# A change to a kernel

A Trainium2 kernel in raw Bass. Each change is traced through the code before it is run; then its result is given, and at the end why.

## The inputs

From the reference program:

~~~python
D_MODEL = 1024
BATCH = 1
SEQ = 1024
DEPTH = 1
DEC_BATCH = 8
DEC_SEQ = 4
PAST_LEN = 8192
PAGE_SIZE = 128
D_MIX = 2 * D_MODEL
D_SSM = D_MIX // 2
SSM_HEAD_DIM = 64
SSM_HEADS = D_SSM // SSM_HEAD_DIM
SSM_GROUPS = 2
HEADS_PER_GROUP = SSM_HEADS // SSM_GROUPS
SSM_STATE = 128
CONV_K = 4
C_CONV = D_SSM + 2 * SSM_GROUPS * SSM_STATE
SSD_CHUNK = 128
D_SG = D_MIX - D_SSM
SG_CHUNK = 128
SG_HEADS = 8
SG_HEAD_DIM = D_SG // SG_HEADS
IN_COLS = D_SSM + C_CONV + SSM_HEADS + 2 * D_SG
N_EXPERT_GROUPS = 4
EXPERTS_PER_GROUP = 8
N_EXPERTS = N_EXPERT_GROUPS * EXPERTS_PER_GROUP
TOP_K = 2
D_FF_EXPERT = D_MODEL // 2
MOE_BLOCK = 128
EPS = 1e-6
kernel_name = 'hymba_ssd_gmlp_hiermoe_step'
~~~

The reference program's inputs, by name, type and shape:

~~~text
x_prompt: float32 [1, 1024, 1024]
x_sample: float32 [8, 4, 1024]
state_conv: float32 [1, 8, 3, 1536]
state_ssm: float32 [1, 8, 2, 8, 64, 128]
norm_mix_w: float32 [1, 1024]
w_in: float32 [1, 1024, 4624]
conv_w: float32 [1, 4, 1536]
conv_b: float32 [1, 1536]
dt_bias: float32 [1, 16]
a_log: float32 [1, 16]
d_skip: float32 [1, 16]
ssm_norm_w: float32 [1, 1024]
sg_norm_w: float32 [1, 1024]
sg_w: float32 [1, 8, 128, 128]
sg_b: float32 [1, 8, 128]
w_out: float32 [1, 2048, 1024]
norm_ffn_w: float32 [1, 1024]
w_router_group: float32 [1, 1024, 4]
b_router_group: float32 [1, 4]
w_router_expert: float32 [1, 1024, 32]
b_router_expert: float32 [1, 32]
w_gate: float32 [1, 32, 1024, 512]
w_up: float32 [1, 32, 1024, 512]
w_down: float32 [1, 32, 512, 1024]
norm_final_w: float32 [1024]
~~~

## The kernel

This version passes the check below. Parts that the changes do not touch are left out, as marked.

~~~python
import math
from contextlib import ExitStack
import concourse.bass as bass
from concourse import mybir
ALU = mybir.AluOpType
ACT = mybir.ActivationFunctionType
AX = mybir.AxisListType
F32 = mybir.dt.float32
I32 = mybir.dt.int32
U32 = mybir.dt.uint32
F32R = mybir.dt.float32r
P = 128
D = 1024
KT = D // P
SEQ = 1024
DEC_B, DEC_S = 8, 4
TS = DEC_B * DEC_S
T = SEQ + TS
NT = SEQ // P
HEADS, HD, NSTATE, GROUPS = 16, 64, 128, 2
CONV_K = 4
C_CONV = D + 2 * GROUPS * NSTATE
SGH = 8
E, EG, EPG = 32, 4, 8
FF = D // 2
EPS = 1e-6
MAXBLK = -(-2 * T // P) + E
# ... lines 28 to 32 left out
CT_N = 12
N_TILES = 36
Q_Z, Q_V = 12, 20
def wait(eng, sem, value):
    if not (isinstance(value, int) and value <= 0):
        eng.wait_ge(sem, value)
def then_own(eng, ins, sem, value):
    ins.then_inc(sem, 1)
    eng.wait_ge(sem, value)
def rows_of(t):
    return TS if isinstance(t, int) and t == NT else P
def split_product(nc, acc, parts_l, parts_r, start, stop):
    (lh, ll), (rh, rl) = parts_l, parts_r
    nc.tensor.matmul(acc, lh, rh, start=start, stop=False)
    nc.tensor.matmul(acc, lh, rl, start=False, stop=False)
    return nc.tensor.matmul(acc, ll, rh, start=False, stop=stop)
# ... lines 49 to 53 left out
    def after(ins):
        done(ins)
        pool.wait_ge(C["const_made"], made[0])
    def select(t, pattern, base, mult, op=ALU.is_ge, fill=0.0):
        after(nc.gpsimd.affine_select(out=t, in_=t, compare_op=op, fill=fill, base=base, pattern=pattern,
                                      channel_multiplier=mult))
# ... lines 60 to 63 left out
    for name, step, mult, op in (("le", 1, -1, ALU.is_ge), ("lt", 1, -1, ALU.is_gt), ("gt", -1, 1, ALU.is_gt)):
# ... lines 65 to 88 left out
SMALL_AT = 152320
ARENA = 203904
TABLES_AT = 194560
PLACE_AT = SMALL_AT + 20480
GROUP = 3
def front(nc, A, S, C, bank):
    with ExitStack() as ctx:
        def sem(name):
            return ctx.enter_context(nc.semaphore(name))
        at = S["at"]
        used = [SMALL_AT]
        def own(name, shape, dt=F32):
            t = at(name, used[0], shape, dt)
            used[0] += -(-4 * math.prod(shape[1:]) // 32) * 32
            assert used[0] <= ARENA, (name, used[0])
            return t
# ... lines 105 to 145 left out
        tail = own("tail", [P, CT_N, DEC_B + 1, CONV_K - 1])
# ... lines 147 to 158 left out
        def late(name, shape):
            t = at(name, spare[0], shape)
            spare[0] += -(-4 * math.prod(shape[1:]) // 32) * 32
            assert spare[0] <= old_conv_at + 2464, name
            return t
# ... lines 164 to 168 left out
        run, dtk = S["run"], S["dtk"]
# ... lines 170 to 182 left out
        hn = [at("hn0", SMALL_AT, [P, D]), at("hn1", SMALL_AT + 7168, [P, D])]
        junk = at("junk", SMALL_AT + 11264, [P, D])
# ... lines 185 to 198 left out
        zeroed, consts_done = sem("zeroed"), sem("consts_done")
        out_stored = sem("front_out_stored")
# ... lines 201 to 205 left out
        yo_used, yd_used, gated, y_rms, yn_ready = (sem(n) for n in ("yo_used", "yd_used", "gated", "y_rms", "yn_ready"))
# ... lines 207 to 213 left out
        late_loaded = sem("late_loaded")
# ... lines 215 to 224 left out
        tail_stored, dve_own, act_own = sem("tail_stored"), sem("dve_own"), sem("act_own")
# ... lines 226 to 240 left out
        def rows(t):
            return slice(t * P, t * P + rows_of(t))
        block = ctx.enter_context(nc.Block())
        @block.sync
        def _(sp):
            def load_w(q):
                sp.dma_start(w[q % 2][:], A["w_in_tiles"][q]).then_inc(w_loaded[q % 2], 16)
            def load_x(t):
                src = xs if t == NT else xp[rows(t), :]
# ... lines 250 to 439 left out
        def _(pe):
# ... lines 441 to 473 left out
            def turn(q):
# ... lines 475 to 479 left out
                for g in range(3):
# ... lines 481 to 486 left out
                    for s in range(4 if g < 2 else 1):
                        t = 4 * g + s
                        r = rows_of(t)
                        dst = bank[3 + g][:, s * P:(s + 1) * P] if t < NT else bank[5][0:TS, 384:512]
                        last = nc.tensor.transpose(dst, feat[j][:, t * P:t * P + r], C["ident"][:])
# ... lines 492 to 506 left out
                last = nc.tensor.transpose(bank[6][0:r, 32 * t:32 * t + 32], dt_raw[:, rows(t)], C["ident"][0:32, 0:32])
# ... lines 508 to 514 left out
            for q in range(3, Q_V):
# ... lines 516 to 529 left out
                if q == Q_Z + 3:
                    pe.wait_ge(seg_ready, 1)
                    acc = bank[6][0:TS, :].rearrange("p (h l) -> p h l", h=HEADS)
# ... lines 533 to 564 left out
                        last = nc.tensor.transpose(banks[half][:, q * P:q * P + r], y_t[0:r, k * P:(k + 1) * P], C["ident"][0:r, 0:r])
                    last.then_inc(yT_psum, 1)
            for i in range(NT):
# ... lines 568 to 577 left out
                def sums(quarters):
                    for q in quarters:
                        if q >= 2:
                            pe.wait_ge(seg_exp, 4 * i + q)
                        acc = bank[6 + q % 2][:].rearrange("p (h l) -> p h l", h=4)
                        nc.tensor.matmul(acc, gt_r[:], seg_h[:, 4 * q:4 * q + 4, :], start=True, stop=False)
                        nc.tensor.matmul(acc, gt_r[:], seg_l[:, 4 * q:4 * q + 4, :], start=False, stop=True).then_inc(seg_psum, 1)
                def diag(hd):
# ... lines 586 to 668 left out
                        last = nc.tensor.transpose(banks[half][:, q * P:q * P + r], hn[t % 2][0:r, k * P:(k + 1) * P], C["ident"][0:r, 0:r])
# ... lines 670 to 676 left out
            def counts(g):
                pe.wait_ge(assigned, g + 1)
                acc = bank[7][:, 0:E * (GROUP + 1)].rearrange("p (t e) -> p t e", e=E)
# ... lines 680 to 743 left out
                                last = nc.tensor.transpose(bank[6 + c // 4][0:TS, (c % 4) * P:(c % 4 + 1) * P], yoT_s[:, c, :], C["ident"][:])
# ... lines 745 to 773 left out
        def _(act):
            links = [0]
            S["act_own"] = act_own, links
            def after(ins):
                links[0] += 1
                then_own(act, ins, act_own, links[0])
            def norm_stats(t):
# ... lines 781 to 784 left out
                nc.scalar.activation(stat[j][0:r, 1:2], stat[j][0:r, 0:1], ACT.Sqrt, bias=C["eps"][0:r, :],
                                     scale=1.0 / D).then_inc(rms_done, 1)
# ... lines 787 to 1018 left out
        def _(dve):
            for j in range(2):
                nc.vector.memset(raw[j][:, 0:3], 0.0).then_inc(zeroed, 1)
            links = [0]
# ... lines 1023 to 1026 left out
            def after(ins):
                linked(ins)
                dve.wait_ge(dve_own, links[0])
# ... lines 1030 to 1094 left out
            def dt_begin():
                dve.wait_ge(dt_psum, NB3 + 1)
                got = bank[6][:, 0:32 * (NT + 1)].rearrange("p (t c) -> p t c", c=32)
# ... lines 1098 to 1196 left out
            for i in range(NT):
# ... lines 1198 to 1232 left out
                for g in range(GROUPS):
# ... lines 1234 to 1237 left out
                    ins = nc.vector.tensor_tensor(y[:, s], y[:, s], z[:, s], ALU.mult)
# ... lines 1239 to 1265 left out
            def finish_sg(t):
# ... lines 1267 to 1270 left out
                for q in range(2):
                    dve.wait_ge(sv_psum, 2 * t + q + 1)
                    hs = slice(4 * q, 4 * q + 4)
                    got = bank[6 + q][:].rearrange("p (h t) -> p h t", h=4)[:, :, 0:r]
                    if r == P:
                        ins = nc.vector.tensor_tensor(ysgt[:, hs, :], got, sgb[:, hs, :], ALU.add)
                    else:
                        for hh in range(4):
                            seqs = lambda s: s.rearrange("p (b s) -> p b s", s=DEC_S)
                            ins = nc.vector.tensor_tensor(seqs(ysgt[:, 4 * q + hh, 0:TS]), seqs(got[:, hh, :]),
# ... lines 1281 to 1327 left out
            def route(g):
                t0 = GROUP * g
                tiles = slice(t0, t0 + GROUP)
# ... lines 1331 to 1366 left out
            def gates(g):
                tiles = slice(GROUP * g, GROUP * (g + 1))
# ... lines 1369 to 1377 left out
                after(nc.vector.tensor_tensor(S["gate"][:, tiles, :], top, wide(r1[:, 3, :], 2), ALU.mult))
            def count(g):
                tiles = slice(GROUP * g, GROUP * (g + 1))
                dve.wait_ge(count_psum, g + 1)
                wait(dve, counted, g)
                got = bank[7][:, 0:E * (GROUP + 1)].rearrange("p (t e) -> p t e", e=E)
                after(nc.vector.tensor_tensor(S["before"][:, tiles, :], got[:, 0:GROUP, :], run[:].unsqueeze(1).to_broadcast([P, GROUP, E]), ALU.add))
                nc.vector.tensor_tensor(run[:], got[:, GROUP, :], run[:], ALU.add).then_inc(counted, 1)
            def place(g):
                tiles = slice(GROUP * g, GROUP * (g + 1))
                if g == 0:
                    dve.wait_ge(old_stored, 16 * DEC_B)
# ... lines 1390 to 1401 left out
                dve.wait_ge(dve_own, links[0])
# ... lines 1403 to 1421 left out
            for g in range(3):
                for k in range(16):
                    if g == 0:
                        if k == 0:
                            dve.wait_ge(late_loaded, 32)
# ... lines 1427 to 1464 left out
        def _(pool):
# ... lines 1466 to 1468 left out
            def store_turned(q, dst, col):
                j = 0 if q >= Q_V else q % 2
                pool.wait_ge(tr_free, 3 * turn_of(q) + 3)
                pool.dma_start(dst[0:SEQ, col:col + P].rearrange("(t p) c -> p t c", p=P), stage[j][:, 0:NT, :]).then_inc(stage_stored[j], 16)
                pool.dma_start(dst[SEQ:T, col:col + P], stage[j][0:TS, NT, :]).then_inc(stage_stored[j], 16)
            def segs(i):
                pool.wait_ge(seg_psum, 4 * i + 1)
                for seg, part in ((seg_h, dta_h), (seg_l, dta_l)):
                    ins = nc.gpsimd.tensor_tensor(seg[:], C["le"][:].unsqueeze(1).to_broadcast([P, HEADS, P]),
# ... lines 1478 to 1484 left out
            for q in range(Q_V - 1):
# ... lines 1486 to 1493 left out
                if q == Q_Z + 1:
                    pool.wait_ge(consts_done, N_CONSTS)
                    for seg, part in ((seg_hs, dta_h), (seg_ls, dta_l)):
                        ins = nc.gpsimd.tensor_tensor(seg[:], le_s[:].unsqueeze(1).to_broadcast([TS, HEADS, TS]),
# ... lines 1498 to 1512 left out
            for i in range(NT):
# ... lines 1514 to 1523 left out
                wait(pool, gated, i)
# ... lines 1525 to 1546 left out
def experts(nc, A, S, C, bank):
    with ExitStack() as ctx:
        def sb(name, shape, dt=F32):
            return ctx.enter_context(nc.sbuf_tensor(name, shape, dt))
        def sem(name):
            return ctx.enter_context(nc.semaphore(name))
        at = S["at"]
        used = [TABLES_AT]
        def own(name, shape, dt=F32):
            t = at(name, used[0], shape, dt)
            used[0] += -(-4 * math.prod(shape[1:]) // 32) * 32
            assert used[0] <= ARENA, (name, used[0])
            return t
        N_ASG = 2 * (NT + 1)
        over = own("over", [P, E, NT + 1])
        n_blk, blk_end, row0 = own("n_blk", [P, E]), own("blk_end", [P, E]), own("row0", [P, E])
# ... lines 1563 to 1573 stand in the diff
        wgu, wd, wgu_h = (S[n] for n in ("wgu", "wd", "wgu_h"))
        wgu_l = at("wgu_l", 104448, [P, KT, 2, FF], F32R)
# ... lines 1576 to 1584 stand in the diff
        src_ready, dst_ready, xg_loaded = sem("src_ready"), sem("dst_ready"), sem("xg_loaded")
        gu_split, gu_used = sem("gu_split"), sem("gu_used")
        down_high, down_split, down_used = sem("down_high"), sem("down_split"), sem("down_used")
        x_high, h_high = sem("xb_high"), sem("h_high")
        silu_done, hid_ready = sem("silu_done"), sem("hid_ready")
# ... lines 1590 to 1596 stand in the diff
            return eng.value_load(blk_i[0:1, MAXBLK:MAXBLK + 1], min_val=MINBLK - 3, max_val=MAXBLK - 3)
        @block.sync
        def _(sp):
            def expert(i):
                e = sp.value_load(blk_i[0:1, bass.ds(i, 1)], min_val=0, max_val=E - 1)
                return bass.ds(e, 1)
            def load_gate_up(i):
                e = expert(i)
                at = [held(sp, i * 4 + (p - 3)) for p in range(4)]
                for p in range(4):
                    wait(sp, gu_split, at[p])
                    sp.dma_start(wgu[:, 2 * p:2 * p + 2].rearrange("p k n f -> p (k n f)"), A["w_gate_up"][e, p].rearrange("e p f -> p (e f)")).then_inc(gate_up_loaded[p], 16)
            def load_down(i):
                e = expert(i)
                at = [held(sp, i * 4 + (p - 3)) for p in range(4)]
# ... lines 1612 to 1636 stand in the diff
                                    bounds_check=T - 1, oob_is_err=False).then_inc(xg_loaded, 16)
            m = blocks_but_three(pool)
            def gather(i):
                wait(pool, xg_loaded, i * 16)
                then_own(pool, nc.gpsimd.tensor_copy(src[:], of_row[:, 0, bass.ds(i, 1)]), src_ready, i)
                wait(pool, xT_psum, i * 2)
                pool.sem_inc(holder, 1)
                pool.indirect_dma_start(out=xg[:], out_offset=None, in_=S["hn"],
# ... lines 1645 to 1669 stand in the diff
                pe.wait_ge(xg_loaded, i * 16 + 16)
                wait(pe, xT_done, i)
                for half in range(2):
                    for q in range(4):
                        last = nc.tensor.transpose(bank[4 + half][:, q * P:(q + 1) * P], xg[:, (4 * half + q) * P:(4 * half + q + 1) * P],
                                                   C["ident"][:])
                    last.then_inc(xT_psum, 1)
            def gate_up(i):
                wait(pe, hid_ready, i)
                for k in range(KT):
                    if k % 2 == 0:
                        pe.wait_ge(gu_split, i * 4 + (k // 2 + 1))
# ... lines 1682 to 1686 left out
                    if k % 2:
                        last.then_inc(gu_used, 1)
            def turn_hid(i):
                pe.wait_ge(hid_ready, i + 1)
                for f in range(FF // P):
                    last = nc.tensor.transpose(bank[6][:, f * P:(f + 1) * P], hid[:, f * P:(f + 1) * P], C["ident"][:])
                last.then_inc(hT_psum, 1)
            def down(i, first=2, turn_hid_at=None):
                pe.wait_ge(hT_done, i + 1)
                parts = (hT_h, hT_l) if first == 2 else (last_h, last_l)
                wait(pe, y_done, i if first == 2 else 0)
                for f in range(FF // P):
                    if f == turn_hid_at:
                        turn_hid(i + 1)
                    pe.wait_ge(down_split, i * 4 + (f + 1))
# ... lines 1702 to 1704 left out
                                             start=(f == 0), stop=(f == FF // P - 1))
                    last.then_inc(down_used, 1)
            for a in range(N_ASG):
                if a % (2 * GROUP) == 0 and a < 4 * GROUP + 1:
                    pe.wait_ge(placed, 1 if a < 4 * GROUP else 2)
                r = P if a < 2 * NT else TS
# ... lines 1711 to 1717 stand in the diff
            gate_up(0)
            turn_x(1)
            turn_hid(0)
            with pe.Fori(1, m + 1) as i:
                gate_up(i)
                turn_x(i + 1)
                down(i - 1)
                turn_hid(i)
# ... lines 1726 to 1731 stand in the diff
                for p in pieces:
                    act.wait_ge(gate_up_loaded[p], i * 16 + 16)
                    wait(act, gu_used, i * 4 + (p - 3))
                    s = slice(2 * p, 2 * p + 2)
                    nc.scalar.copy(wgu_h[:, s], wgu[:, s]).then_inc(gu_high, 1)
            def high_down(i, pieces=range(4)):
                for p in pieces:
                    act.wait_ge(down_loaded[p], i * 16 + 16)
                    wait(act, down_used, i * 4 + (p - 3))
                    nc.scalar.copy(wd_h[:, p, :], wd[:, p, :]).then_inc(down_high, 1)
            def high_x(i):
                act.wait_ge(xT_psum, i * 2 + 2)
                wait(act, gu_used, i * 4)
                nc.scalar.copy(xh[:], S["banks45"][:].rearrange("p (k t) -> p k t", k=KT)).then_inc(x_high, 1)
            def silu(i):
                act.wait_ge(gu_used, i * 4 + 4)
                wait(act, hid_ready, i)
                nc.scalar.activation(act_g[:], bank[0][:, :], ACT.Silu).then_inc(silu_done, 1)
            def high_hid(i, part=hT_h):
                act.wait_ge(hT_psum, i + 1)
                wait(act, down_used, i * 4 if part is hT_h else 0)
                nc.scalar.copy(part[:], bank[6][:].rearrange("p (k t) -> p k t", k=4)).then_inc(h_high, 1)
            high_x(0)
            m = blocks_but_three(act) + 1
            def block_of(i):
                high_gate_up(i + 1, range(3))
                silu(i)
                high_x(i + 1)
                high_gate_up(i + 1, range(3, 4))
                high_down(i)
                high_hid(i)
            block_of(0)
            with act.Fori(1, m + 1) as i:
                block_of(i)
            silu(m + 1)
# ... lines 1767 to 1772 stand in the diff
            def after(ins):
                links[0] += 1
                then_own(dve, ins, chain, links[0])
            after(nc.vector.tensor_tensor(over[:], S["run"][:].unsqueeze(2).to_broadcast([P, E, NT + 1]),
                                          C["row_step"][:].unsqueeze(1).to_broadcast([P, E, NT + 1]), ALU.is_gt))
            after(nc.vector.tensor_reduce(n_blk[:], over[:], AX.X, ALU.add))
# ... lines 1779 to 1782 left out
            def blocks_of(a0, a1):
# ... lines 1784 to 1788 left out
                nc.vector.tensor_tensor(in_block[:, a0:a1, :], C["column_no"][:, 0:WIDE].unsqueeze(1).to_broadcast([P, n, WIDE]),
                                        of_block[:, a0:a1].unsqueeze(2).to_broadcast([P, n, WIDE]), ALU.is_equal).then_inc(placed, 1)
            def place_last():
# ... lines 1792 to 1796 left out
                tiles = slice(2 * GROUP, 3 * GROUP)
# ... lines 1798 to 1810 left out
            nc.vector.tensor_scalar(blk_i[:, MAXBLK:], blk_end[0:1, E - 1:E], -3.0, None, ALU.add).then_inc(table_ready, 1)
            after(nc.vector.tensor_scalar(ended[:], blk_end[0:MAXBLK, :], C["row_no"][0:MAXBLK, :], None, ALU.is_le))
            after(nc.vector.tensor_reduce(blk_col[:], ended[:], AX.X, ALU.add))
            nc.vector.tensor_scalar(blk_col[:], blk_col[:], float(E - 1), None, ALU.min).then_inc(blk_ready, 1)
            dve.wait_ge(rows_psum, 1)
            signed = of_row_f[:, 1, :]
            after(nc.vector.tensor_copy(signed, bank[0][:, 0:MAXBLK]))
            after(nc.vector.tensor_scalar(of_row_f[:, 2, :], signed, 0.0, float(4 * T), ALU.is_equal, ALU.mult))
            after(nc.vector.scalar_tensor_tensor(out=of_row_f[:, 0, :], in0=signed, scalar=-1.0, in1=signed, op0=ALU.mult, op1=ALU.max))
            after(nc.vector.scalar_tensor_tensor(out=of_row_f[:, 0, :], in0=of_row_f[:, 0, :], scalar=-1.0, in1=of_row_f[:, 2, :],
# ... lines 1821 to 1835 stand in the diff
                for p in pieces:
                    dve.wait_ge(gu_high, i * 4 + (p + 1))
                    s = slice(2 * p, 2 * p + 2)
                    nc.vector.tensor_tensor(wgu_l[:, s], wgu[:, s], wgu_h[:, s].bitcast(F32), ALU.subtract).then_inc(gu_split, 1)
            def low_x(i):
                dve.wait_ge(x_high, i + 1)
                nc.vector.tensor_tensor(xl[:], S["banks45"][:].rearrange("p (k t) -> p k t", k=KT), xh[:].bitcast(F32), ALU.subtract).then_inc(xT_done, 1)
            def low_down(i, pieces=range(4)):
                for p in pieces:
                    dve.wait_ge(down_high, i * 4 + (p + 1))
                    nc.vector.tensor_tensor(wd_l[:, p, :], wd[:, p, :], wd_h[:, p, :].bitcast(F32), ALU.subtract).then_inc(down_split, 1)
            def low_hid(i, parts=(hT_h, hT_l)):
                dve.wait_ge(h_high, i + 1)
                nc.vector.tensor_tensor(parts[1][:], bank[6][:].rearrange("p (k t) -> p k t", k=4), parts[0][:].bitcast(F32),
                                        ALU.subtract).then_inc(hT_done, 1)
# ... lines 1851 to 1854 left out
            def block_of(i, first=False):
                low_gate_up(i + 1, range(3))
                gated(i)
                low_x(i + 1)
                low_gate_up(i + 1, range(3, 4))
                low_down(i)
                if not first:
                    unload_y(i - 1)
                low_hid(i)
# ... lines 1864 to 1991 stand in the diff
        def sb(name, shape, dt=F32):
            return ctx.enter_context(nc.sbuf_tensor(name, shape, dt))
        C = {
            "ident": sb("ident", [P, P]), "eps": sb("eps", [P, 1]), "ones": sb("ones", [P, P]), "le": sb("le", [P, P]),
            "lt": sb("lt", [P, P]), "gt": sb("gt", [P, P]), "same": sb("same", [TS, TS]),
            "repeat": sb("repeat", [DEC_S, TS]),
            "expert_no": sb("expert_no", [P, E]), "row_step": sb("row_step", [P, NT + 1]),
            "row_no": sb("row_no", [P, 1]), "token_no": sb("token_no", [P, NT + 1, 2]), "column_no": sb("column_no", [P, P]),
            "const_made": ctx.enter_context(nc.semaphore("const_made")), "holder": ctx.enter_context(nc.semaphore("holder")),
# ... lines 2001 to 2003 left out
        bank = [pair[b // 2][:, 512 * (b % 2):512 * (b % 2 + 1)] for b in range(8)]
        S["banks23"], S["banks45"] = pair[1], pair[2]
        S["gate"] = sb("gate", [P, NT + 1, 2])
        S["hot"] = sb("hot", [P, NT + 1, 2, E])
        S["before"] = sb("before", [P, NT + 1, E])
        S["run"] = sb("run", [P, E])
# ... lines 2010 to 2012 left out
        def at(name, offset, shape, dt=F32):
            return nc.alloc_sbuf_tensor_at(name, shape, dt, offset=base + offset)
        S["at"] = at
        S["place"] = at("place", PLACE_AT, [P, 2 * (NT + 1), P], F32R)
        S["wgu"], S["wd"] = at("wgu", 0, [P, KT, 2, FF]), at("wd", 32768, [P, FF // P, D])
        S["wgu_h"] = at("wgu_h", 57344, [P, KT, 2, FF], F32R)
        for name, parts in (("gate_up_loaded", 4), ("down_loaded", 4)):
# ... lines 2020 to 2033 stand in the diff
    w = w_in[0]
    z, xbc, u, v = w[:, :COL_X], w[:, COL_X:COL_DT], w[:, COL_U:COL_U + D], w[:, COL_U + D:]
    pairs = [part[:, i * P:(i + 1) * P] for i in range(NT) for part in (v, u)]
    columns = np.concatenate([xbc, z, *pairs], axis=1)
    return {
        "x_prompt": x_prompt, "x_sample": x_sample,
# ... lines 2040 to 2054 left out
def kernel(**inputs):
# ... lines 2056 to 2060 left out
    arrays, A = {}, {}
    for name, a in laid_out(_np, **inputs).items():
        arrays[f"in_{name}"] = _np.ascontiguousarray(a)
        A[name] = nc.dram_tensor(f"in_{name}", a.shape, _mybir.dt.from_np(a.dtype), kind="ExternalInput").ap()
    for name, shape in OUTPUTS.items():
        A[name] = nc.dram_tensor(f"out_{name}", shape, F32, kind="ExternalOutput").ap()
    S = {name: nc.dram_tensor(f"scratch_{name}", shape, F32, kind='Internal').ap() for name, shape in SCRATCH.items()}
    program(nc, A, S)
    r = _run(nc, [arrays], core_ids=[0])
# ... lines 2070 to 2076 stand in the diff
~~~

## The check

Each version is built for the chip and then run in the instruction-level simulator with its race detector on. The run must end, and the outputs must be finite and agree with the reference within bounds. A version can fail by a data race, a semaphore race, a deadlock, NaN or inf, wrong values, a read of memory that it has not written, or a refusal by the build. The simulator fills memory that was never written with NaN and refuses most reads of bytes that still belong to an earlier tile.

## Change 1, to the kernel above

~~~diff
--- before.py
+++ after.py
@@ -1563,11 +1563,21 @@
         ended = own("ended", [MAXBLK, E])
         blk_col = own("blk_col", [MAXBLK, 1])
         blk_i = own("blk_i", [1, MAXBLK + 1], I32)
+        of_expert_at = used[0]
         of_expert, of_block = own("of_expert", [P, N_ASG, E]), own("of_block", [P, N_ASG])
         in_block = own("in_block", [P, N_ASG, WIDE], F32R)
         of_row_f = own("of_row_f", [P, 3, MAXBLK])
-        of_row = own("of_row", [P, 2, MAXBLK], I32)
+        of_row = own("of_row", [P, 3, MAXBLK], I32)
         src, dst = own("src", [P, 1], I32), own("dst", [P, 1], I32)
+        end_at = [of_expert_at]
+        def late(name, shape, dt=F32):
+            t = at(name, end_at[0], shape, dt)
+            end_at[0] += -(-4 * math.prod(shape[1:]) // 32) * 32
+            assert end_at[0] <= of_expert_at + 4 * N_ASG * E, name
+            return t
+        in_last, out_row_f = late("in_last", [P, NT + 1, 2]), late("out_row_f", [P, NT + 1])
+        out_row, late_row = late("out_row", [P, NT + 1], I32), late("late_row", [P, 2, 2], I32)
+        late_gate, st = late("late_gate", [P, 2, 2]), late("st_f", [P, NT + 3, 4])
         act_g, hid, xg = at("act_g", 49152, [P, FF]), at("hid", 51200, [P, FF]), at("xg", 53248, [P, D])
         xh, xl = at("xh_blk", 92160, [P, KT, P], F32R), at("xl_blk", 96256, [P, KT, P], F32R)
         yb = at("yb", 100352, [P, D])
@@ -1576,9 +1586,18 @@
         wd_h, wd_l = at("wd_h", 137216, [P, FF // P, D], F32R), at("wd_l", 153600, [P, FF // P, D], F32R)
         hT_h, hT_l = at("hT_h", 169984, [P, FF // P, P], F32R), at("hT_l", 172032, [P, FF // P, P], F32R)
         last_h, last_l = at("last_h", 92160, [P, FF // P, P], F32R), at("last_l", 96256, [P, FF // P, P], F32R)
+        w_final, h_first = at("w_final", 190464, [P, D]), at("h_first", 174080, [P, FIRST, D])
+        h_rest = at("h_rest", 0, [P, NT + 1 - FIRST, D])
+        yy = [at(f"yy{t}", o, [P, 2, D]) for t, o in enumerate((20480, 57344, 104448, 65536, 112640, 73728, 120832, 81920, 129024))]
+        junk = at("junkf", 169984, [P, D])
+        diag = [at("diag0", 90112, [P, 2, 2, P]), at("diag1", 49152, [P, 2, 2, P])]
+        h = [h_first[:, t, :] if t < FIRST else h_rest[:, t - FIRST, :] for t in range(NT + 1)]
+        h += [wgu[:, KT - 1].rearrange("p n f -> p (n f)"), xg[:]]
+        yy = [y[:] for y in yy] + [wd[:, 0:2, :], wd[:, 2:4, :]]
+        gate = [S["gate"][:, t, :] for t in range(NT + 1)] + [late_gate[:, j, :] for j in range(2)]
         table_ready = sem("table_ready")
         chain, begun = S["dve_own"]
-        blk_ready, blk_psum = sem("blk_ready"), sem("blk_psum")
+        blk_ready = sem("blk_ready")
         placed = sem("placed")
         zeroed, rows_psum, rows_ready = sem("zeroed"), sem("rows_psum"), sem("rows_ready")
         gate_up_loaded, down_loaded, gu_high = S["gate_up_loaded"], S["down_loaded"], S["gu_high"]
@@ -1590,7 +1609,21 @@
         xT_psum, xT_done = sem("xTb_psum"), sem("xTb_done")
         hT_psum, hT_done = sem("hT_psum"), sem("hT_done")
         y_done, y_stored = sem("y_done"), sem("y_stored")
+        loaded = [sem(f"final_loaded{t}") for t in range(NT)]
+        loaded, loaded_at = loaded + [loaded[1]], [48 + 32, 64, 32, 32, 32, 32, 32, 32, 64]
+        late_loaded, out_stored = sem("late_loaded"), sem("out_stored")
+        summed, rms, out_ready = (sem(n) for n in ("summed", "rms", "out_ready"))
+        diag_ready, pe_summed = sem("diag_ready"), sem("pe_summed")
         holder = C["holder"]
+        def live(t):
+            return TS if t == NT else P
+        def psum_of(t, half):
+            return bank[(0, 6, 2, 4)[ON_PE.index(t)] + half][:, :]
+        def is_loaded(eng, t):
+            if t <= NT:
+                eng.wait_ge(loaded[t], loaded_at[t])
+            else:
+                eng.wait_ge(late_loaded, 16 * 5)
         block = ctx.enter_context(nc.Block())
         def blocks_but_three(eng):
             eng.wait_ge(table_ready, 2)
@@ -1612,25 +1645,41 @@
                 for p in range(4):
                     wait(sp, down_split, at[p])
                     sp.dma_start(wd[:, p, :], A["w_down"][e, p * P:(p + 1) * P, :].rearrange("e p d -> p (e d)")).then_inc(down_loaded[p], 16)
+            for t in range(2):
+                rows, n = ((slice(0, SEQ), P), (slice(SEQ, T), TS))[t]
+                tiles = slice(0, NT) if t == 0 else slice(NT, NT + 1)
+                sp.dma_start(S["gates"][rows, :].rearrange("(t p) k -> p t k", p=n), S["gate"][0:n, tiles, :]).then_inc(loaded[0], 16)
             m = blocks_but_three(sp) + 1
             load_gate_up(1)
+            sp.wait_ge(rows_ready, 1)
+            sp.dma_start(w_final[:], A["norm_final_w"][0].partition_broadcast(P)).then_inc(loaded[0], 16)
+            for t in range(FIRST):
+                sp.dma_start(h[t], S["h"][t * P:t * P + P, :]).then_inc(loaded[t], 16)
             with sp.Fori(0, m) as i:
                 load_gate_up(i + 2)
                 load_down(i + 1)
+            def load_h(t):
+                sp.dma_start(h[t][0:live(t), :], S["h"][t * P:t * P + live(t), :]).then_inc(loaded[t], 16)
+            sp.wait_ge(gu_split, m * 4 + 8)
+            sp.sem_inc(holder, 1)
+            load_h(NT)
+            load_h(4)
             load_down(m + 1)
-            sp.dma_start(S["w_final"][:], A["norm_final_w"][0].partition_broadcast(P)).then_inc(S["final_loaded"][0], 16)
-            sp.wait_ge(rows_ready, 1)
-            for j in range(FIRST):
-                sp.dma_start(S["h_final"][:, j, :], S["h"][j * P:(j + 1) * P, :]).then_inc(S["final_loaded"][j], 16)
-            sp.wait_ge(gu_split, m * 4 + 8)
-            for t in range(FIRST, NT + 1):
-                sp.dma_start(S["h_late"][0:rows_of(t), t - FIRST, :], S["h"][t * P:t * P + rows_of(t), :]).then_inc(S["final_loaded"][t], 16)
+            for t in (5, 6, 7):
+                load_h(t)
+            picked = S["picked"].rearrange("(k t) d -> t k d", k=2)
             sp.wait_ge(y_stored, m * 16 + 32)
-            sp.sem_inc(holder, 1)
+            for t in (8, 1, 0, 2, 3, 4, 5, 6, 7):
+                used = 0 if t == 0 else (t + 1) // 2
+                if used:
+                    sp.wait_ge(gu_used, m * 4 + (4 + used))
+                sp.sem_inc(holder, 1)
+                sp.dma_start(yy[t][0:live(t)], picked[t * P:t * P + live(t)]).then_inc(loaded[t], 16)
         @block.gpsimd
         def _(pool):
             nc.gpsimd.memset(xg[:], 0.0).then_inc(zeroed, 1)
-            pool.wait_ge(zeroed, 1)
+            nc.gpsimd.memset(yb[:], 0.0).then_inc(zeroed, 1)
+            pool.wait_ge(zeroed, 2)
             pool.wait_ge(rows_ready, 1)
             pool.indirect_dma_start(out=xg[:], out_offset=None, in_=S["hn"],
                                     in_offset=bass.IndirectOffsetOnAxis(ap=of_row[:, 0, 0:1], axis=0),
@@ -1645,25 +1694,75 @@
                                         in_offset=bass.IndirectOffsetOnAxis(ap=src[:], axis=0),
                                         bounds_check=T - 1, oob_is_err=False).then_inc(xg_loaded, 16)
             def scatter(i):
-                wait(pool, y_stored, i * 16)
-                then_own(pool, nc.gpsimd.tensor_copy(dst[:], of_row[:, 1, bass.ds(i, 1)]), dst_ready, i + 1)
+                pool.wait_ge(y_stored, i * 16 + 32)
+                pool.sem_inc(holder, 1)
+                then_own(pool, nc.gpsimd.tensor_copy(dst[:], of_row[:, 1, bass.ds(i, 1)]), dst_ready, i + 3)
                 pool.wait_ge(y_done, i + 1)
                 pool.sem_inc(holder, 1)
                 pool.indirect_dma_start(out=S["picked"], out_offset=bass.IndirectOffsetOnAxis(ap=dst[:], axis=0),
                                         in_=yb[:], in_offset=None, bounds_check=2 * T - 1, oob_is_err=False).then_inc(y_stored, 16)
             gather(1)
+            for j in range(2):
+                if j:
+                    pool.wait_ge(y_stored, 16)
+                then_own(pool, nc.gpsimd.tensor_copy(dst[:], of_row[:, 1, bass.ds(m + (1 + j), 1)]), dst_ready, j + 1)
+                pool.indirect_dma_start(out=S["picked"], out_offset=bass.IndirectOffsetOnAxis(ap=dst[:], axis=0),
+                                        in_=yb[:], in_offset=None, bounds_check=2 * T - 1, oob_is_err=False).then_inc(y_stored, 16)
             gather(2)
             with pool.Fori(1, m + 1) as i:
                 gather(i + 2)
                 scatter(i - 1)
             scatter(m)
+            last = m + 2
+            pool.wait_ge(rows_ready, 2)
+            then_own(pool, nc.gpsimd.memset(late_gate[:], 0.0), zeroed, 3)
+            for j in range(2):
+                nc.gpsimd.tensor_copy(late_row[:, j, 0:1], of_row[:, 0, bass.ds(m + (1 + j), 1)]).then_inc(zeroed, 1)
+                nc.gpsimd.tensor_copy(late_row[:, j, 1:2], of_row[:, 2, bass.ds(m + (1 + j), 1)]).then_inc(zeroed, 1)
+            pool.wait_ge(zeroed, 7)
+            is_loaded(pool, 0)
+            def late_gather(j, out, table, k=0, into=late_loaded):
+                pool.indirect_dma_start(out=out, out_offset=None, in_=table,
+                                        in_offset=bass.IndirectOffsetOnAxis(ap=late_row[:, j, k:k + 1], axis=0),
+                                        bounds_check=(2 * T if k else T) - 1, oob_is_err=False).then_inc(into, 16)
+            def store(n):
+                t = ORDER[n]
+                r = live(t)
+                rows = out_row[0:r, t:t + 1] if t <= NT else late_row[:, t - NT - 1, 0:1]
+                pool.wait_ge(out_ready, n + 2)
+                pool.indirect_dma_start(out=A["y"], out_offset=bass.IndirectOffsetOnAxis(ap=rows, axis=0), in_=h[t][0:r, :],
+                                        in_offset=None, bounds_check=T - 1, oob_is_err=False).then_inc(out_stored, 16)
+            pool.wait_ge(gu_split, m * 4 + 12)
+            pool.sem_inc(holder, 1)
+            late_gather(0, h[NT + 1], S["h"])
+            for j in range(2):
+                late_gather(j, late_gate[:, j, :], S["gates"])
+            for n in range(STORED_FIRST):
+                store(n)
+            for t in range(NT + 1):
+                is_loaded(pool, t)
             scatter(m + 1)
-            last = m + 2
-            then_own(pool, nc.gpsimd.tensor_copy(src[:], of_row[:, 1, bass.ds(last, 1)]), dst_ready, last + 1)
+            then_own(pool, nc.gpsimd.tensor_copy(src[:], of_row[:, 1, bass.ds(last, 1)]), dst_ready, last + 3)
+            pool.wait_ge(y_stored, m * 16 + 64)
             pool.wait_ge(y_done, last + 1)
             pool.sem_inc(holder, 1)
             pool.indirect_dma_start(out=S["picked"], out_offset=bass.IndirectOffsetOnAxis(ap=src[:], axis=0),
                                     in_=xg[:], in_offset=None, bounds_check=2 * T - 1, oob_is_err=False).then_inc(y_stored, 16)
+            for n in range(STORED_FIRST, STORED_FIRST + 2):
+                store(n)
+            pool.wait_ge(down_split, m * 4 + 12)
+            pool.wait_ge(y_stored, m * 16 + 80)
+            pool.sem_inc(holder, 1)
+            for k in range(2):
+                late_gather(0, yy[NT + 1][:, k, :], S["picked"], k)
+            late_gather(1, h[NT + 2], S["h"], 0, xg_loaded)
+            for k in range(2):
+                late_gather(1, yy[NT + 2][:, k, :], S["picked"], k, xg_loaded)
+            for n in range(STORED_FIRST + 2, NT + 2):
+                store(n)
+            pool.wait_ge(out_stored, 16 * (NT + 2))
+            store(NT + 2)
+            pool.wait_ge(out_stored, 16 * (NT + 3))
         @block.tensor
         def _(pe):
             def turn_x(i):
@@ -1711,7 +1810,7 @@
                 last = nc.tensor.matmul(bank[0][:, 0:WIDE], S["place"][0:r, a, :], in_block[0:r, a, :], start=(a == 0), stop=(a == N_ASG - 1))
             last.then_inc(rows_psum, 1)
             pe.wait_ge(blk_ready, 1)
-            nc.tensor.matmul(bank[1][0:1, 0:MAXBLK], blk_col[:], C["ident"][0:MAXBLK, 0:MAXBLK], start=True, stop=True).then_inc(blk_psum, 1)
+            nc.tensor.matmul(bank[1][0:1, 0:MAXBLK], blk_col[:], C["ident"][0:MAXBLK, 0:MAXBLK], start=True, stop=True).then_inc(rows_psum, 1)
             pe.wait_ge(rows_ready, 1)
             m = blocks_but_three(pe) + 1
             turn_x(0)
@@ -1726,6 +1825,19 @@
             gate_up(m + 1)
             down(m, turn_hid_at=2)
             down(m + 1, first=4)
+            for n, t in enumerate(ON_PE):
+                is_loaded(pe, t)
+                if n == 0:
+                    pe.wait_ge(diag_ready, 8)
+                    pe.wait_ge(hT_done, m + 2)
+                if n >= 2:
+                    pe.wait_ge(y_done, m + (n - 1))
+                for half in range(2):
+                    s = slice(half * 512, (half + 1) * 512)
+                    acc = psum_of(t, half)
+                    nc.tensor.matmul(acc, C["ident"][:], h[t][:, s], start=True, stop=False)
+                    nc.tensor.matmul(acc, diag[n // 2][:, n % 2, 0, :], yy[t][:, 0, s], start=False, stop=False)
+                    nc.tensor.matmul(acc, diag[n // 2][:, n % 2, 1, :], yy[t][:, 1, s], start=False, stop=True).then_inc(pe_summed, 1)
         @block.scalar
         def _(act):
             def high_gate_up(i, pieces):
@@ -1767,6 +1879,25 @@
             high_down(m + 1, range(2))
             high_hid(m + 1, last_h)
             high_down(m + 1, range(2, 4))
+            act_own, links = S["act_own"]
+            def after(ins):
+                links[0] += 1
+                then_own(act, ins, act_own, links[0])
+            act.wait_ge(down_used, m * 4 + 4)
+            act.sem_inc(holder, 1)
+            for t in ORDER:
+                r = live(t)
+                if t in ON_PE:
+                    for half in range(2):
+                        act.wait_ge(pe_summed, 2 * ON_PE.index(t) + half + 1)
+                        after(nc.scalar.activation(junk[:, half * 512:(half + 1) * 512], psum_of(t, half), ACT.Square,
+                                                   accum_out=st[:, t, 2 * half:2 * half + 1]))
+                    after(nc.scalar.activation(st[:, t, 2:3], st[:, t, 2:3], ACT.Identity, bias=C["eps"][:], scale=1.0 / D))
+                    nc.scalar.activation(st[:, t, 1:2], st[:, t, 0:1], ACT.Sqrt, bias=st[:, t, 2:3], scale=1.0 / D).then_inc(rms, 1)
+                else:
+                    act.wait_ge(summed, ON_DVE.index(t) + 1)
+                    after(nc.scalar.activation(junk[0:r, :], h[t][0:r, :], ACT.Square, accum_out=st[0:r, t, 0:1]))
+                    nc.scalar.activation(st[0:r, t, 1:2], st[0:r, t, 0:1], ACT.Sqrt, bias=C["eps"][0:r, :], scale=1.0 / D).then_inc(rms, 1)
         @block.vector
         def _(dve):
             links = begun
@@ -1821,15 +1952,16 @@
                                                  op0=ALU.add, op1=ALU.add))
             after(nc.vector.tensor_scalar(of_row_f[:, 2, :], signed, 0.0, float(T), ALU.is_lt, ALU.mult))
             after(nc.vector.tensor_tensor(of_row_f[:, 1, :], of_row_f[:, 0, :], of_row_f[:, 2, :], ALU.add))
-            nc.vector.tensor_copy(of_row[:], of_row_f[:, 0:2, :]).then_inc(rows_ready, 1)
-            dve.wait_ge(blk_psum, 1)
+            nc.vector.tensor_copy(of_row[:, 0:2, :], of_row_f[:, 0:2, :]).then_inc(rows_ready, 1)
+            dve.wait_ge(rows_psum, 2)
             nc.vector.tensor_copy(blk_i[:, 0:MAXBLK], bank[1][0:1, 0:MAXBLK]).then_inc(table_ready, 1)
+            nc.vector.tensor_scalar(of_row[:, 2, :], of_row_f[:, 0, :], float(T), None, ALU.add).then_inc(rows_ready, 1)
             def gated(i):
                 dve.wait_ge(silu_done, i + 1)
                 wait(dve, hT_psum, i)
                 nc.vector.tensor_tensor(hid[:], act_g[:], bank[1][:, :], ALU.mult).then_inc(hid_ready, 1)
             def unload_y(i):
-                wait(dve, y_stored, i * 16)
+                dve.wait_ge(y_stored, i * 16 + 32)
                 dve.wait_ge(down_used, i * 4 + 4)
                 nc.vector.tensor_copy(yb[:], S["banks23"][:]).then_inc(y_done, 1)
             def low_gate_up(i, pieces):
@@ -1864,128 +1996,81 @@
             block_of(0, first=True)
             with dve.Fori(1, m + 1) as i:
                 block_of(i)
-            gated(m + 1)
-            low_down(m + 1, range(2))
-            low_hid(m + 1, (last_h, last_l))
-            unload_y(m)
-            low_down(m + 1, range(2, 4))
-            dve.wait_ge(down_used, (m + 1) * 4 + 4)
-            nc.vector.tensor_copy(xg[:], S["banks45"][:]).then_inc(y_done, 1)
-FIRST = 4
-ON_PE = [1, 3, 5, 7]
-ORDER = [8, 0, 1, 2, 3, 4, 5, 6, 7]
-def combine(nc, A, S, C, bank):
-    with ExitStack() as ctx:
-        def sb(name, shape, dt=F32):
-            return ctx.enter_context(nc.sbuf_tensor(name, shape, dt))
-        def sem(name):
-            return ctx.enter_context(nc.semaphore(name))
-        at = S["at"]
-        yy = [at(f"yy{t}", 49152 + 8192 * t, [P, 2, D]) for t in range(NT + 1)]
-        h = [S["h_final"][:, t, :] if t < FIRST else S["h_late"][:, t - FIRST, :] for t in range(NT + 1)]
-        w = S["w_final"]
-        junk = at("junkf", 122880, [P, D])
-        st = at("st_f", 126976, [P, NT + 1, 4])
-        diag = at("diag", 20480, [P, len(ON_PE), 2, P])
-        loaded, loaded_at = S["final_loaded"], [48, 64, 32, 32, 32, 32, 32, 32, 64]
-        out_stored = sem("out_stored")
-        summed, rms, out_ready = (sem(n) for n in ("summed", "rms", "out_ready"))
-        diag_ready, pe_summed = sem("diag_ready"), sem("pe_summed")
-        on_dve = [t for t in ORDER if t not in ON_PE]
-        block = ctx.enter_context(nc.Block())
-        @block.sync
-        def _(sp):
-            for t in (8, 1, 0, 3, 2, 5, 4, 7, 6):
-                r = rows_of(t)
-                sp.dma_start(yy[t][0:r], S["picked"].rearrange("(k t) d -> t k d", k=2)[t * P:t * P + r]).then_inc(loaded[t], 16)
-        @block.gpsimd
-        def _(pool):
-            for n, t in enumerate(ORDER):
-                r = rows_of(t)
-                pool.wait_ge(out_ready, n + 1)
-                dst = A["y_sample"] if r == TS else A["y_prompt"][t * P:t * P + r, :]
-                pool.dma_start(dst, h[t][0:r, :]).then_inc(out_stored, 16)
-            pool.wait_ge(out_stored, 16 * (NT + 1))
-        def psum_of(t, half):
-            return bank[2 * (ON_PE.index(t) % 4) + half]
-        @block.tensor
-        def _(pe):
-            pe.wait_ge(diag_ready, 2 * len(ON_PE))
-            for n, t in enumerate(ON_PE):
-                pe.wait_ge(loaded[t], loaded_at[t])
-                for half in range(2):
-                    s = slice(half * 512, (half + 1) * 512)
-                    acc = psum_of(t, half)[:, :]
-                    nc.tensor.matmul(acc, C["ident"][:], h[t][:, s], start=True, stop=False)
-                    nc.tensor.matmul(acc, diag[:, n, 0, :], yy[t][:, 0, s], start=False, stop=False)
-                    nc.tensor.matmul(acc, diag[:, n, 1, :], yy[t][:, 1, s], start=False, stop=True).then_inc(pe_summed, 1)
-        @block.scalar
-        def _(act):
-            act_own, links = S["act_own"]
-            def after(ins):
-                links[0] += 1
-                then_own(act, ins, act_own, links[0])
-            for t in ORDER:
-                r = rows_of(t)
-                if t in ON_PE:
-                    for half in range(2):
-                        act.wait_ge(pe_summed, 2 * ON_PE.index(t) + half + 1)
-                        after(nc.scalar.activation(junk[:, half * 512:(half + 1) * 512], psum_of(t, half)[:, :], ACT.Square,
-                                                   accum_out=st[:, t, 2 * half:2 * half + 1]))
-                    after(nc.scalar.activation(st[:, t, 2:3], st[:, t, 2:3], ACT.Identity, bias=C["eps"][:], scale=1.0 / D))
-                    nc.scalar.activation(st[:, t, 1:2], st[:, t, 0:1], ACT.Sqrt, bias=st[:, t, 2:3], scale=1.0 / D).then_inc(rms, 1)
-                else:
-                    act.wait_ge(summed, on_dve.index(t) + 1)
-                    after(nc.scalar.activation(junk[0:r, :], h[t][0:r, :], ACT.Square, accum_out=st[0:r, t, 0:1]))
-                    nc.scalar.activation(st[0:r, t, 1:2], st[0:r, t, 0:1], ACT.Sqrt, bias=C["eps"][0:r, :], scale=1.0 / D).then_inc(rms, 1)
-        @block.vector
-        def _(dve):
-            dve_own, links = S["dve_own"]
-            def after(ins):
-                links[0] += 1
-                then_own(dve, ins, dve_own, links[0])
+            def make_diag(n):
+                for k in range(2):
+                    nc.vector.tensor_scalar(diag[n // 2][:, n % 2, k, :], C["ident"][:], gate[ON_PE[n]][:, k:k + 1], None, ALU.mult).then_inc(diag_ready, 1)
             def add(t):
-                r = rows_of(t)
-                dve.wait_ge(loaded[t], loaded_at[t])
+                r = live(t)
+                is_loaded(dve, t)
                 for k in range(2):
-                    ins = nc.vector.scalar_tensor_tensor(out=h[t][0:r, :], in0=yy[t][0:r, k, :], scalar=S["gate"][0:r, t, k:k + 1],
+                    ins = nc.vector.scalar_tensor_tensor(out=h[t][0:r, :], in0=yy[t][0:r, k, :], scalar=gate[t][0:r, k:k + 1],
                                                          in1=h[t][0:r, :], op0=ALU.mult, op1=ALU.add)
                     if k == 0:
                         after(ins)
                     else:
                         ins.then_inc(summed, 1)
             def norm(t):
-                r = rows_of(t)
+                r = live(t)
                 dve.wait_ge(rms, ORDER.index(t) + 1)
                 after(nc.vector.reciprocal(st[0:r, t, 3:4], st[0:r, t, 1:2]))
                 if t in ON_PE:
                     for half in range(2):
                         s = slice(half * 512, (half + 1) * 512)
-                        ins = nc.vector.scalar_tensor_tensor(out=h[t][:, s], in0=psum_of(t, half)[:, :], scalar=st[:, t, 3:4], in1=w[:, s],
+                        ins = nc.vector.scalar_tensor_tensor(out=h[t][:, s], in0=psum_of(t, half), scalar=st[:, t, 3:4], in1=w_final[:, s],
                                                              op0=ALU.mult, op1=ALU.mult)
                 else:
-                    ins = nc.vector.scalar_tensor_tensor(out=h[t][0:r, :], in0=h[t][0:r, :], scalar=st[0:r, t, 3:4], in1=w[0:r, :],
+                    ins = nc.vector.scalar_tensor_tensor(out=h[t][0:r, :], in0=h[t][0:r, :], scalar=st[0:r, t, 3:4], in1=w_final[0:r, :],
                                                          op0=ALU.mult, op1=ALU.mult)
                 ins.then_inc(out_ready, 1)
-            for n, t in enumerate(ON_PE):
-                for k in range(2):
-                    nc.vector.tensor_scalar(diag[:, n, k, :], C["ident"][:], S["gate"][:, t, k:k + 1], None, ALU.mult).then_inc(diag_ready, 1)
+            flat_last = in_last[:].rearrange("p t k -> p (t k)")
+            after(nc.vector.tensor_scalar(flat_last, of_block[:], 2.0, blk_end[:, E - 1:E], ALU.add, ALU.is_ge))
+            after(nc.vector.tensor_reduce(out_row_f[:], in_last[:], AX.X, ALU.max))
+            after(nc.vector.tensor_scalar(out_row_f[:], out_row_f[:], float(4 * T), -1.0, ALU.mult, ALU.add))
+            nc.vector.tensor_tensor(out_row[:], out_row_f[:], C["token_no"][:, :, 0], ALU.add).then_inc(out_ready, 1)
+            make_diag(0)
+            make_diag(1)
+            gated(m + 1)
+            low_down(m + 1, range(2))
+            low_hid(m + 1, (last_h, last_l))
+            dve.wait_ge(hid_ready, m + 2)
+            make_diag(2)
+            make_diag(3)
+            unload_y(m)
+            low_down(m + 1, range(2, 4))
             add(NT)
+            dve.wait_ge(down_used, (m + 1) * 4 + 4)
+            nc.vector.tensor_copy(xg[:], S["banks45"][:]).then_inc(y_done, 1)
+            add(1)
+            norm(NT)
             add(0)
-            norm(NT)
-            for t in range(2, NT, 2):
-                add(t)
-                norm(t - 2)
-                norm(t - 1)
-            norm(NT - 2)
-            norm(NT - 1)
+            norm(1)
+            norm(0)
+            add(3)
+            norm(2)
+            norm(3)
+            add(5)
+            norm(4)
+            norm(5)
+            norm(6)
+            add(9)
+            norm(7)
+            norm(9)
+            dve.wait_ge(xg_loaded, m * 16 + 80)
+            dve.sem_inc(holder, 1)
+            add(10)
+            norm(10)
+FIRST = 4
+ON_PE = [2, 4, 6, 7]
+ON_DVE = [8, 1, 0, 3, 5, 9, 10]
+ORDER = [8, 1, 0, 2, 3, 4, 5, 6, 7, 9, 10]
+STORED_FIRST = 2
 OUTPUTS = {
-    "y_prompt": (SEQ, D), "y_sample": (TS, D), "conv_tail": (P, CT_N, DEC_B + 1, CONV_K - 1),
+    "y": (T, D), "conv_tail": (P, CT_N, DEC_B + 1, CONV_K - 1),
     "ssm_prompt": (NSTATE, D), "ssm_sample": (DEC_B, NSTATE, D), "sg_v_sample": (TS, D),
 }
 SCRATCH = {
     "z": (T, D), "xb": (T, D + GROUPS * NSTATE), "bct": (2 * GROUPS * NSTATE, T), "uT": (D, T), "v": (T, D), "yT": (D, T),
-    "h": (T, D), "hn": (T, D), "picked": (2 * T, D),
+    "h": (T, D), "hn": (T, D), "picked": (2 * T, D), "gates": (T, 2),
 }
 def program(nc, A, S):
     with ExitStack() as ctx:
@@ -2020,14 +2105,7 @@
             S[name] = [ctx.enter_context(nc.semaphore(f"{name}{p}")) for p in range(parts)]
         S["gu_high"] = ctx.enter_context(nc.semaphore("gu_high"))
         front(nc, A, S, C, bank)
-        S["w_final"] = at("w_final", 190464, [P, D])
-        S["h_final"] = at("h_final", 174080, [P, FIRST, D])
-        S["h_late"] = at("h_late", 0, [P, NT + 1 - FIRST, D])
-        late = [ctx.enter_context(nc.semaphore(f"f_loaded{t}")) for t in (4, 5, 7, 6)]
-        first = [ctx.enter_context(nc.semaphore(f"final_loaded{j}")) for j in range(FIRST)]
-        S["final_loaded"] = first + [late[0], late[1], late[3], late[2], first[1]]
         experts(nc, A, S, C, bank)
-        combine(nc, A, S, C, bank)
 def laid_out(np, x_prompt, x_sample, state_conv, state_ssm, norm_mix_w, w_in, conv_w, conv_b, dt_bias, a_log, d_skip,
              ssm_norm_w, sg_norm_w, sg_w, sg_b, w_out, norm_ffn_w, w_router_group, b_router_group, w_router_expert,
              b_router_expert, w_gate, w_up, w_down, norm_final_w):
@@ -2070,7 +2148,7 @@
     got = {name: r.results[0][f"out_{name}"] for name in OUTPUTS}
     tail = got["conv_tail"].transpose(2, 3, 1, 0).reshape(1, DEC_B + 1, CONV_K - 1, C_CONV)
     state = (GROUPS, HEADS // GROUPS, HD, NSTATE)
-    return (got["y_prompt"].reshape(1, SEQ, D), got["y_sample"].reshape(DEC_B, DEC_S, D), tail[:, 0:1],
+    return (got["y"][0:SEQ].reshape(1, SEQ, D), got["y"][SEQ:].reshape(DEC_B, DEC_S, D), tail[:, 0:1],
             got["ssm_prompt"].T.reshape(1, 1, *state), tail[:, 1:],
             got["ssm_sample"].transpose(0, 2, 1).reshape(1, DEC_B, *state),
             got["sg_v_sample"].reshape(1, DEC_B, DEC_S, D))
~~~

### Trace

1. Hunks in order.
- New SBUF names: `of_row` gains plane 2; `in_last`, `out_row`, `late_row`, `late_gate`, `st` overlay `of_expert`; `w_final`, `h_first`, `h_rest`, `yy`, `junk`, `diag` at fixed offsets; `h[9]`=`wgu[:,7]`, `h[10]`=`xg`, `yy[9]`, `yy[10]`=`wd` halves. `blk_psum` is removed.
- Semaphores `loaded`, `late_loaded`, `summed`, `rms`, `out_ready`, `out_stored`, `diag_ready`, `pe_summed`.
- SP: stores `gates`; loads `w_final`, `h`, `yy`.
- Pool: zero scatters, shifted `y_stored` and `dst_ready` counts, late gathers, indirect stores to `y`.
- PE: `rows_psum` reused; sums in banks 0/1, 6/7, 2/3, 4/5.
- ACT, DVE: the combine work moves in. The `combine` block and its boundary go.
- Outputs merged into `y`; scratch `gates`.

2. Names. With pool's `m` written M, the number of blocks is M+3 (indices 0..M+2). SP, PE, ACT use m=M+1. DVE's `m` is set in lines left out; `gated(m + 1)` matches ACT's `silu(m + 1)`, so it is M+1. The last block is L=M+2.

3. `loaded` counts. `loaded[0]`: two `gates` stores, `w_final`, `h[0]`, `yy[0]` = 80 = `48 + 32`. `loaded[1]` serves t=1 and t=8: `h[1]`, `h[8]`, `yy[8]`, `yy[1]` = 64. Others 32. Every wait is for the full total, so no subset meets it. `late_loaded`: 1+2+2 = 80 = `16 * 5`.

4. `y_stored`. Two zero scatters give 32, the second issued after `wait_ge(y_stored, 16)`. `scatter(i)` waits `i*16+32` and ends at `i*16+48`; one DMA is in flight at a time. `scatter(M)` ends at 16M+48; SP waits `m*16+32` = 16M+48. `scatter(M+1)` ends at 16M+64, waited before the last scatter, which ends at 16M+80, waited before the late gathers from `picked`. `unload_y(0)` waits 32, so `yb` stays zero until both zero scatters finish. `dst_ready`: 1, 2, then i+3 up to M+4, then `last + 3` = M+5. All agree.

5. Is every row of `picked` written before SP reads it? Blocks 0..M by real scatters, blocks M+1 and M+2 by zeros, all inside 16M+48. `scatter(M+1)` overwrites rows only after `is_loaded(pool, t)` for t=0..8, which closes the overlap with SP's reads.

6. Placement of `yy` over live buffers. `yy8` 129024..137216 and `yy1` 57344..65536: `yy1` is `wgu_h` k=0,1 (4096 bytes per k), freed by `gu_used` 4L+1 = `m*4+5`, and `used`=1. `yy8` is `wgu_l` k=6,7 (offset 24576); `used`=(8+1)//2=4, the wait is `m*4+8`, the last piece. It comes first in the order, so every later load follows all of `gate_up(L)`. `yy0` 20480..28672 is `wgu` k=5,6, freed by `gu_split >= m*4+8` = 4L+4. `h_rest` spans 5×4096 = 20480, under the same wait. `h[9]` is 28672..32768; pool waits `m*4+12` = 4M+12, the same value. `yy[9]`, `yy[10]` wait `down_split` 4M+12. No overlap stays open.

7. `diag0` 90112..92160 sits between the end of `wgu_h` and `xh`. `diag1` 49152..51200 is `act_g`; `dve.wait_ge(hid_ready, m + 2)` precedes `make_diag(2)`, closing the read by `gated(L)`. `junk` 169984..174080 covers `hT_h`, `hT_l`; ACT waits `down_used >= m*4+4`, the end of `down(m)`, and `down(m+1)` uses `last_h`, `last_l`. The late tables total 96+64+64+32+32+192 = 480 bytes, under 2304. `of_expert` is last used before `placed`, upstream of `rows_psum`.

8. PSUM. n=0 (t=2) writes banks 0/1 after `diag_ready >= 8`, which follows the `hid_ready` wait, so `silu(L)` and `gated(L)` are finished. n=1 writes banks 6/7 after `hT_done >= m+2`, the end of `low_hid(L)`. n=2 writes banks 2/3 after `y_done >= m+1`, `unload_y(m)`. n=3 writes 4/5 after `y_done >= m+2`, the copy to `xg`. ACT reads both halves before `rms`, and `norm` waits for `rms`. While ACT reads half 0, PE writes half 1, another bank. Each group starts with `start=True`.

9. `rows_psum` reuse. Can increment 2 meet DVE's wait for 1? Both come from matmuls; the Trainium skill, TensorE: Matmul & The Clock Gate, states that matmuls complete in program order. `rows_ready` has two DVE increments with no wait between them, and pool, PE, SP wait for 1. For `out_ready`, the `out_row` increment is separated from the next by many waits. For `rows_ready`, both increments come from one engine in a fixed order, with `rows_psum >= 2` between them; value 1 belongs to the `of_row[:, 0:2]` copy. `of_row[:, 2]` is read after `rows_ready >= 2`. `of_row_f[:, 0]` was written under `after`.

10. `summed` order on DVE: 8, 1, 0, 3, 5, 9, 10, equal to `ON_DVE`. `norm` order 8, 1, 0, 2, …, 7, 9, 10 equals `ORDER`; `store(n)` waits n+2, the extra 1 being `out_row`. Does `norm(2)` read `w_final` loaded? `add(0)` waited `loaded[0]`, but `norm(NT)` runs earlier, after `add(8)` and `add(1)`, which wait only on `loaded[1]`.

11. Follow that. `norm(NT)` reads `w_final[0:r, :]`. Its DMA increments `loaded[0]`. Before `norm(NT)` DVE waits on `loaded[1]`, `down_used`, `down_high`, `rms >= 1`, `y_stored`. The old code ran `add(NT)`, `add(0)`, `norm(NT)`, so `loaded[0]` preceded the first read; the new order is `add(NT)`, `add(1)`, `norm(NT)`, `add(0)`. Is there a transitive path? `rms >= 1` rests on `summed >= 1` and on ACT's earlier waits, such as `down_used`. PE's `is_loaded` covers t=2, 4, 6, 7. Pool runs `is_loaded(pool, 0)` after `scatter(M)`; DVE's last `y_stored` wait is `unload_y(M+1)`, value 16M+48, met by `scatter(M)`, issued before that wait. `unload_y` for L is replaced by the plain `xg` copy, which has no `y_stored` wait. SP never waits on `loaded[0]`. The Trainium skill, DMA: Bandwidth & Descriptors, states that completion is not FIFO per issuing engine, so later SP DMAs such as `h[1]` finishing is no promised order. No printed semaphore orders the `w_final` write before `norm(NT)`. This is a data race on `w_final`, benign in time but unordered on every schedule.

12. Deadlock check. Pool `store(0)`, `store(1)` need `norm(8)`, `norm(1)`, which need the `xg` copy, not `scatter(M+1)`. `add(9)` needs late gathers after `store(2)`, `store(3)`, met by `norm(0)`, `norm(2)`. `add(10)`: `xg_loaded` total is 16(M+3)+48 = 16M+96 = `m*16+80`; only the full total is waited. No cycle.

13. Remaining places. `h[10]`=`xg` is gathered after `y_stored` 16M+80 closes the last scatter's read. `store(10)` waits for all earlier stores, so a token in both late blocks is written twice in order, with the same complete value. `y_stored` 16M+80 precedes both `picked` gathers. Tiles 0..8 drop such tokens through the `4*T` offset. `late_gate` is zeroed before its gathers. Three stores and three gathers share semaphores, waited only in full.

14. Weighing. Counts, banks and overlays close. The open point is step 11: the first read of `w_final` in `norm(NT)` precedes any DVE wait on `loaded[0]`. It escapes only if later SP DMAs of the same shape count as ordering the earlier one. The forecast is a data race on `w_final`.

Verdict before the run: it fails with a data race (chance of passing: 30 in 100).

### Result

The version passed the check. It also gave the right result on a Trainium2 chip.

## Why change 1 passed

A near version failed with a data race:

~~~text
RaceCondition: Single-core race (core 0)
WRITE(scratch_picked) without proper synchronization with prior op READ(scratch_picked) that updates final_loaded4 to 32, but this WRITE only waited on final_loaded4 >= 16. Both are SDMA packets (numbered per (queue, engine) ring, over the whole run, in the order their producers registered them): prior is packets on HWDGE queue of SP (qSPDynamicHW) engines 0,1,2,3,4,5,6,7,8,9,10,11,12,13,14,15 (#507 on engine 0); current is packet #122 on SWDGE queue 0 (qPoolDynamic) engine 0: different DMA queues, and nothing but a waited semaphore orders packets across queues. Remedy: wait the earlier DMA's  [cut]
[cut]
~~~

From that version to this one (the hunks that bear on the fault; 4 others are left out):

~~~diff
--- before.py
+++ after.py
@@ -1734,27 +1735,32 @@
             pool.wait_ge(gu_split, m * 4 + 12)
             pool.sem_inc(holder, 1)
-            late_gather(0, late_gate[:, 0, :], S["gates"])
             late_gather(0, h[NT + 1], S["h"])
+            for j in range(2):
+                late_gather(j, late_gate[:, j, :], S["gates"])
+            for n in range(STORED_FIRST):
+                store(n)
+            for t in range(NT + 1):
+                is_loaded(pool, t)
             scatter(m + 1)
-            pool.wait_ge(down_split, m * 4 + 12)
+            then_own(pool, nc.gpsimd.tensor_copy(src[:], of_row[:, 1, bass.ds(last, 1)]), dst_ready, last + 3)
             pool.wait_ge(y_stored, m * 16 + 64)
-            pool.sem_inc(holder, 1)
-            for k in range(2):
-                late_gather(0, yy[NT + 1][:, k, :], S["picked"], k)
-            then_own(pool, nc.gpsimd.tensor_copy(src[:], of_row[:, 1, bass.ds(last, 1)]), dst_ready, last + 3)
             pool.wait_ge(y_done, last + 1)
             pool.sem_inc(holder, 1)
             pool.indirect_dma_start(out=S["picked"], out_offset=bass.IndirectOffsetOnAxis(ap=src[:], axis=0),
                                     in_=xg[:], in_offset=None, bounds_check=2 * T - 1, oob_is_err=False).then_inc(y_stored, 16)
-            store(0)
+            for n in range(STORED_FIRST, STORED_FIRST + 2):
+                store(n)
+            pool.wait_ge(down_split, m * 4 + 12)
             pool.wait_ge(y_stored, m * 16 + 80)
-            pool.wait_ge(late_loaded, 64)
             pool.sem_inc(holder, 1)
-            late_gather(1, late_gate[:, 1, :], S["gates"])
-            late_gather(1, h[NT + 2], S["h"])
             for k in range(2):
-                late_gather(1, yy[NT + 2][:, k, :], S["picked"], k)
-            for n in range(1, NT + 3):
+                late_gather(0, yy[NT + 1][:, k, :], S["picked"], k)
+            late_gather(1, h[NT + 2], S["h"], 0, xg_loaded)
+            for k in range(2):
+                late_gather(1, yy[NT + 2][:, k, :], S["picked"], k, xg_loaded)
+            for n in range(STORED_FIRST + 2, NT + 2):
                 store(n)
+            pool.wait_ge(out_stored, 16 * (NT + 2))
+            store(NT + 2)
             pool.wait_ge(out_stored, 16 * (NT + 3))
         @block.tensor
~~~

The sharpest point is `picked`. SP reads all of it into `yy[0..8]` once `y_stored` covers the earlier blocks, and Pool then scatters the last two blocks over the rows it had zeroed. The loop `for t in range(NT + 1): is_loaded(pool, t)` before `scatter(m + 1)` waits for every `loaded[t]` in full.

The near version lacks that loop. Its message names a read of `scratch_picked` that takes `final_loaded4` to 32, which is the `yy[4]` load. The other access is a Pool-queue write that knew only 16. The message does not say whether it is `scatter(m + 1)` or the last scatter from `xg`; both now come after the loop. The rule is the message's: across DMA queues, only a waited semaphore orders packets.

The second point is `w_final`, read by `norm(NT)` before `add(0)` waits on `loaded[0]`. SP issues it before `h[1]`, a 128-partition load on the same queue. The Trainium skill, DMA: Bandwidth & Descriptors, states that such a load uses all 16 engines, that each engine takes descriptors in ring order, and that its semaphore increment lands only after that engine's earlier writes. `add(NT)` waits `loaded[1] >= 64` (`h[1]`, `h[8]`, `yy[8]`, `yy[1]`), so `w_final` has landed. No version without this order is shown.

The trace in hindsight. Step 11 went wrong: "later SP DMAs such as `h[1]` finishing is no promised order". It took the headline "not FIFO per issuing engine" and dropped its condition. The page's example is a later DMA on one engine, which says nothing about the other 15. The step never counted engines.

The printed code shows `sp.dma_start(w_final[:], ...)` ahead of `sp.dma_start(h[t], ...)`, with `h[1]` on 128 partitions, and `is_loaded(dve, t)` at 64 in `add(NT)` ahead of `norm(NT)`. The passing version has this read order, and it is not a race. Step 14 named this escape and did not test it.

Step 5 closed the `picked` hazard correctly. Step 13's "Three stores and three gathers" is miscounted: eleven stores share `out_stored`, five gathers share `late_loaded`, and three late gathers go to `xg_loaded`. Step 9's "no wait between them" is also wrong as written: `dve.wait_ge(rows_psum, 2)` stands between the two `rows_ready` increments, as the same step says later.

To carry over. When a reordering puts a read ahead of the wait on its DMA's own semaphore, check whether the reader has already waited in full on a later 16-engine DMA from the same queue before calling it a race. A write from another queue over data that a DMA is still reading needs a wait that shows the read complete, such as one on that read's full count or on that of a later 16-engine DMA from the read's queue.
